# A change to a kernel

A Trainium2 kernel in raw Bass. Each change is traced through the code before it is run; then its result is given, and at the end why.

## The inputs

From the reference program:

~~~python
D_MODEL = 1024
BATCH = 1
SEQ = 512
DEPTH = 1
N_MEM = 256
Q_BLOCK = 128
RMS_EPS = 1e-6
NEG_INF = -1e30
ROPE_THETA = 10000.0
POS_OFFSET_MAX = 1024
DIFF_HEADS = 8
DIFF_HALF_DIM = 32
DIFF_V_DIM = 2 * DIFF_HALF_DIM
DIFF_QK_WIDTH = DIFF_HEADS * 2 * DIFF_HALF_DIM
DIFF_WIDTH = DIFF_HEADS * DIFF_V_DIM
MLA_HEADS = 8
MLA_Q_RANK = 256
MLA_KV_RANK = 128
MLA_NOPE_DIM = 64
MLA_ROPE_DIM = 32
MLA_QK_DIM = MLA_NOPE_DIM + MLA_ROPE_DIM
MLA_V_DIM = 64
MLA_WIDTH = MLA_HEADS * MLA_V_DIM
MIX_WIDTH = DIFF_WIDTH + MLA_WIDTH
IN_SPLITS = (DIFF_QK_WIDTH,
             2 * DIFF_QK_WIDTH,
             2 * DIFF_QK_WIDTH + DIFF_WIDTH,
             2 * DIFF_QK_WIDTH + DIFF_WIDTH + MLA_Q_RANK,
             2 * DIFF_QK_WIDTH + DIFF_WIDTH + MLA_Q_RANK + MLA_KV_RANK)
IN_PROJ_WIDTH = IN_SPLITS[-1] + MLA_ROPE_DIM
MEM_HEADS = 4
MEM_HEAD_DIM = 128
MEM_WIDTH = MEM_HEADS * MEM_HEAD_DIM
N_GROUPS = 4
EXPERTS_PER_GROUP = 8
N_EXPERTS = N_GROUPS * EXPERTS_PER_GROUP
def setup_inputs(seed=0):
    out = dict(first_inputs(seed))
    for name, value in second_inputs(seed + 1).items():
        if name != "x":
            out[name + "_2"] = value
    return out
def setup_inputs(seed=0):
    import zlib
    import numpy as np
    out = dict(_drawn_inputs(seed))
    spreads = {}
    factors = {'diff_lambda_q2': 3.245,
     'diff_lambda_k2': 7.009,
     'norm_cross_g': 8.0,
     'norm_mem_g': 5.101,
     'b_group_router': 5.846,
     'b_expert_router': 3.158,
     'ln_mix_2': 3.029,
     'ln_ffn_2': 2.937,
     'ln_mem_2': 8.0,
     'gdn_norm_2': 5.245,
     'swa_sinks_2': 35.524,
     'ln_kv_2': 8.0}
    for name, (base, spread) in spreads.items():
        noise = np.random.default_rng([zlib.crc32(name.encode()), seed]).standard_normal(out[name].shape)
        drawn = base * np.exp(spread * noise) if base else spread * noise
        out[name] = jnp.asarray(drawn.astype(out[name].dtype))
    for name, factor in factors.items():
        out[name] = (out[name] * factor).astype(out[name].dtype)
    return out
~~~

## The kernel

This version passes the check below. Parts that the changes do not touch are left out, as marked.

~~~python
import math
from collections import defaultdict
from contextlib import ExitStack
import concourse.bass as bass
import numpy as np
from concourse import mybir
F32 = mybir.dt.float32
F32R = mybir.dt.float32r
I32 = mybir.dt.int32
U32 = mybir.dt.uint32
ALU = mybir.AluOpType
ACT = mybir.ActivationFunctionType
AX_X = mybir.AxisListType.X
P = 128
S = 512
D = 1024
KT = D // P
QT = S // P
NMEM = 256
# ... lines 20 to 22 left out
MLA_HEADS, MLA_NOPE, MLA_ROPE, MLA_V = 8, 64, 32, 64
MLA_QK = MLA_NOPE + MLA_ROPE
MEM_HEADS, MEM_DH1, MEM_DH2 = 4, 128, 64
N_GROUPS, PER_GROUP = 4, 8
# ... lines 27 to 36 left out
ROW_W = D + 4
# ... lines 38 to 45 left out
RING, SPLIT, BANKS = 6, 3, 2
# ... lines 47 to 67 left out
for _n, _k in (("norm_mix", KT), ("norm_cross", KT), ("norm_mem", KT), ("norm_ffn", KT), ("ln_mem", KT),
               ("ln_mix0", KT), ("ln_mix1", KT), ("ln_ffn0", KT), ("ln_ffn1", KT), ("ln_kv", KT),
               ("ln_final", KT), ("mla_q", 2), ("mla_kv", 1), ("mla_out", 4), ("diff_out", 1),
               ("gdn_norm", 1), ("conv", 18 * CONV_K), ("sinks", SWA_HEADS), ("lam", 4 * DIFF_HALF),
               ("a_log", 1), ("dt", 1), ("router_b", 36), ("norm_final", KT)):
    VEC[_n] = (_w, _k)
# ... lines 74 to 81 stand in the diff
        STAGES += [("kv", 3, KT, P, S), ("swaq", 8, KT, P, S), ("out1", KT, KT, P, S)]
    for _p, _n in enumerate(FF_PARTS):
        STAGES += [(f"gu{_l}{_p}", 2 * _n, KT, P, S), (f"down{_l}{_p}", KT, _n, P, S)]
BASE = {}
_t = 0
for _s in STAGES:
    BASE[_s[0]] = _t
# ... lines 89 to 91 left out
TILE = [_s for _s in STAGES for _ in range(_s[1])]
# ... lines 93 to 100 left out
    def done(self, ins, name, label=None, by=1):
        ins.then_inc(self.sem(name), by)
        self.count[name] = self.count.get(name, 0) + by
        if label is not None:
            self.seen[name, label] = self.count[name]
# ... lines 106 to 109 left out
    def need(self, eng, name, label):
        self.wait(eng, name, self.plan[name, label])
# ... lines 112 to 114 left out
def program(nc, a, plan):
    with ExitStack() as ctx:
        ev = Events(nc, ctx, plan)
        done, need, step = ev.done, ev.need, ev.step
        at = [16512]
# ... lines 120 to 125 left out
        X, _ = place("x", [P, KT, S], F32)
        AR, ar_at = place("split_acts", [P, 32, S], F32R)
        AF, _ = place("split_acts_as_f32", [P, 32, S], F32, ar_at)
        WRAW, w_at = place("w_raw", [P, RING, 1024], F32)
        WH, _ = place("w_high", [P, SPLIT, 1024], F32R)
        WL, _ = place("w_low", [P, SPLIT, 1024], F32R)
        W_PLACES, _ = place("w_places", [P, RING + 2 * SPLIT, 1024], F32, w_at)
        H, h_at = place("h", [P, 8, S], F32)
        HR, _ = place("h_as_split", [P, 8, S], F32R, h_at)
        R_TILE = H[:, 7, :]
        SC, sc_at = place("scratch", [P, 2, S], F32)
        SCI, _ = place("scratch_as_int", [P, 2, S], I32, sc_at)
        G, g_at = place("g", [P, 24, S], F32)
        GR, _ = place("g_as_split", [P, 24, S], F32R, g_at)
        GI, _ = place("g_as_int", [P, 24, S], I32, g_at)
        CB, _ = place("consts", [P, CONST_W], F32)
        VB, _ = place("vectors", [P, VEC_W], F32)
        ROOTS, _ = place("roots", [P, 64], F32)
        LB, _ = place("lists", [P, LISTS_W], F32)
        COL, col_at = place("columns", [P, 96], F32)
        COLI, _ = place("columns_as_int", [P, 96], I32, col_at)
        COLU, _ = place("columns_as_uint", [P, 96], U32, col_at)
        pairs = [ctx.enter_context(nc.psum_tensor(f"ps_pair{i}", [P, 2, 512], F32)) for i in range(2)]
        ps_t = [ctx.enter_context(nc.psum_tensor(f"ps_turn{i}", [P, 512], F32)) for i in range(2)]
        ps_o, ps_m = (ctx.enter_context(nc.psum_tensor(n, [P, 512], F32)) for n in ("ps_out", "ps_shared"))
        ps_lin, ps_s = ([q[:, i, :] for i in range(2)] for q in pairs)
# ... lines 152 to 157 left out
        def vec(name, i=0, n=1, rows=slice(0, P)):
            o = VEC[name][0] + i
            return VB[rows, o:o + n]
# ... lines 161 to 166 left out
        evacuated = [ctx.enter_context(nc.semaphore(f"evacuated{i}")) for i in range(BANKS)]
        def wait_evac(eng, t):
            eng.wait_ge(evacuated[t % BANKS], t // BANKS + 1)
        def wait_stage_evac(eng, name, upto=None):
            last = BASE[name] + (STAGE_OF[name][1] if upto is None else upto) - 1
            for t in (last - 1, last):
                if t >= BASE[name]:
                    wait_evac(eng, t)
        def wait_products(eng, name):
            eng.wait_ge(tile_done, BASE[name] + STAGE_OF[name][1])
        def split_high(act, t):
            _, _, kt, m, _ = TILE[t]
# ... lines 179 to 183 left out
        def split_low(dve, t):
            _, _, kt, m, _ = TILE[t]
            dve.wait_ge(high_ready, t + 1)
            dve.tensor_tensor(WL[:, t % SPLIT, 0:kt * m], WRAW[:, t % RING, 0:kt * m],
                              WH[:, t % SPLIT, 0:kt * m].bitcast(F32), ALU.subtract).then_inc(low_ready, 1)
# ... lines 189 to 191 left out
        class Linear:
            def __init__(self, name, high, low, ready, take_act=None, take_dve=None, before=None, beside=None,
                         opening=None, middle=None, order=None, each=None):
# ... lines 195 to 206 left out
            def early(self, j, n0, n1):
# ... lines 208 to 215 left out
            def tensor_steps(self, pe, j, n0, n1):
                t = self.base + j
                if n0 == 0:
# ... lines 219 to 221 left out
                    if t >= BANKS:
                        wait_evac(pe, t - BANKS)
# ... lines 224 to 284 left out
        def taker(dest, waits=None):
            def take(act, j, t, out):
                if j == 0 and waits:
                    waits(act)
                act.wait_ge(tile_done, t + 1)
                act.copy(dest(j), out).then_inc(evacuated[t % BANKS], 1)
            return take
        def add_to_x(dve, j, t, out):
            dve.wait_ge(tile_done, t + 1)
            dve.tensor_tensor(X[:, j, :], X[:, j, :], out, ALU.add).then_inc(evacuated[t % BANKS], 1)
        held = []
        def claim(pe):
            while held:
                need(pe, *held.pop())
        ones_col = const("ones")[:, 0:1]
        class Norm:
            def __init__(self, name, kt, width, src, gain, dst, high, low, wait_src, wait_dst=None, scale=1.0 / D,
                         early=False, roots_of=None):
                self.name, self.kt, self.width, self.src = name, kt, width, src
                self.gain, self.dst, self.high, self.low = gain, dst, high, low
                self.wait_src, self.wait_dst, self.scale = wait_src, wait_dst, scale
# ... lines 306 to 312 stand in the diff
                    self.wait_tile(act, k)
                    done(act.activation(self.sq_tile(k), self.src(k), ACT.Square), "norm_act", (self.name, "sq", k))
                def vector(dve):
                    need(dve, "norm_act", (self.name, "sq", k))
                    if k:
                        step(dve, dve.tensor_tensor(self.sq_tile(0), self.sq_tile(0), self.sq_tile(k), ALU.add),
                             "norm_dve", (self.name, "sum"))
                return On(scalar=scalar, vector=vector)
            def root(self):
                return On(tensor=self.tensor_sum, scalar=self.scalar_root, vector=self.vector_root)
            def spread(self):
                return On(tensor=self.tensor_spread, scalar=self.scalar_high, vector=self.vector_out)
            def square(self, act, k):
                if k >= 2:
                    need(act, "norm_dve", (self.name, "part", k - 2))
                dst = H[:, 6, :] if k == 0 else H[:, 4 + k % 2, :]
                done(act.activation(dst, self.src(k), ACT.Square), "norm_act", (self.name, "sq", k))
# ... lines 330 to 337 left out
            def steps(self):
                return [On(scalar=self.scalar_squares, vector=self.vector_squares),
                        On(tensor=self.tensor_sum, scalar=self.scalar_root, vector=self.vector_root),
                        On(tensor=self.tensor_spread, scalar=self.scalar_high, vector=self.vector_out)]
            def scalar_squares(self, act):
# ... lines 343 to 345 left out
                if not self.early:
                    self.wait_src(act)
                    for k in range(self.kt):
                        if self.wait_tile:
                            self.wait_tile(act, k)
                        done(act.activation(self.sq[:, k * w:(k + 1) * w], self.src(k), ACT.Square),
# ... lines 352 to 358 stand in the diff
                    return
                for k in range(self.kt):
                    if k == 0 and self.wait_dst:
                        self.wait_dst(act)
                    need(act, "norm_dve", (self.name, "h", k))
# ... lines 364 to 380 left out
            def vector_root(self, dve):
                need(dve, "norm_act", (self.name, "root"))
                rs = ROOTS[:, self.at:self.at + self.columns]
                step(dve, dve.reciprocal(rs, rs), "norm_dve", (self.name, "rstd"))
            def vector_out(self, dve):
                w = self.width
                need(dve, "norm_pe", (self.name, "spread"))
                for k in range(self.kt):
# ... lines 389 to 395 stand in the diff
                if self.high is not None:
                    self.lower(dve, self.kt - 1)
            def vector(self, dve):
# ... lines 399 to 402 left out
            def lower(self, dve, k):
                need(dve, "norm_act", (self.name, "high", k))
                done(dve.tensor_tensor(self.low(k), self.dst(k), self.high(k).bitcast(F32), ALU.subtract),
# ... lines 406 to 418 stand in the diff
                if self.roots_of:
                    claim(pe)
# ... lines 421 to 430 stand in the diff
                self.tensor_spread(pe)
            def ready(self, k):
                return "norm_dve", (self.name, "low", k)
        def add_and_square(norm):
            def take_act(act, j, t, out):
                wait_evac(act, t)
                norm.square(act, j)
            def take_dve(dve, j, t, out):
                add_to_x(dve, j, t, out)
                if j:
                    norm.add_square(dve, j - 1)
            return take_act, take_dve
        class Split:
            def __init__(self, name, kt, src, high, low, waits):
                self.name, self.kt, self.src, self.high, self.low, self.waits = name, kt, src, high, low, waits
# ... lines 446 to 467 left out
            def ready(self, k):
                return "split_dve", (self.name, k)
        class Feed:
            def __init__(self, name, kt, src, gain, high, low, wait_src, wait_dst=None):
                self.name, self.kt, self.src, self.gain = name, kt, src, gain
                self.high, self.low, self.wait_src, self.wait_dst = high, low, wait_src, wait_dst
# ... lines 474 to 491 left out
            def ready(self, k):
                return "feed_dve", (self.name, k)
        class Deferred(Feed):
            def __init__(self, name, gain, high, low, wait_src):
                super().__init__(name, KT, lambda k: X[:, k, :], gain, high, low, wait_src)
# ... lines 497 to 506 left out
            def take_act(self, act, j, t, out):
# ... lines 508 to 510 left out
            def take_dve(self, dve, j, t, out):
# ... lines 512 to 515 left out
            def rest(self):
                def vector(dve):
                    self.lower(dve, KT - 1)
                    self.norm.add_square(dve, KT - 1)
                return On(scalar=lambda act: act.activation(ROOTS[:, 63:64], col(C_EPS), ACT.Sqrt), vector=vector)
# ... lines 521 to 531 left out
        def scaled(dest, by=None, waits=None):
            def take(dve, j, t, out):
                if waits:
                    waits(dve, j)
                dve.wait_ge(tile_done, t + 1)
                d = dest(j)
                if by and by(j) is not None:
                    dve.scalar_tensor_tensor(out=d, in0=out, scalar=by(j), in1=R_TILE, op0=ALU.mult,
                                             op1=ALU.mult).then_inc(evacuated[t % BANKS], 1)
                    return
                dve.tensor_tensor(d, out, R_TILE[0:d.shape[0], :], ALU.mult).then_inc(evacuated[t % BANKS], 1)
            return take
        class On:
            def __init__(self, tensor=None, scalar=None, vector=None, gpsimd=None, sync=None):
                nothing = lambda eng: None
                self.tensor, self.scalar, self.vector = tensor or nothing, scalar or nothing, vector or nothing
                self.gpsimd, self.sync = gpsimd or nothing, sync or nothing
# ... lines 549 to 579 left out
        class Attention:
            def __init__(self, name, heads, kind, scale, scores, probs, turned, pv, out, wait_scores, wait_v,
                         next_tile, wait_out=None, per_tile=2, outs=None, after=None, lazy=False):
                self.outs, self.after, self.beside, self.wait_values = outs or (ps_o, ps_m), after, {}, {}
# ... lines 584 to 618 left out
            def bank(self, m):
                return self.banks[m % len(self.banks)]
            def number(self, n):
                self.u0[n] = turns["n"]
                turns["n"] += len(self.groups[n][2])
            def turns_of(self, n):
                return self.u0[n] + len(self.groups[n][2]) - 1
            def gap(self, n):
                here = lambda k: 0 <= k < len(self.groups)
                if here(n - 2):
                    self.number(n - 2)
                def tensor(pe):
                    if here(n):
                        if n % PER_PAIR == 0:
                            self.wait_scores(pe, n // PER_PAIR)
                        self.pe_scores(pe, n)
                    if here(n - 2):
                        self.pe_turn(pe, n - 2)
                    if here(n - 3):
                        self.pe_values(pe, n - 3)
                def scalar(act):
                    if here(n - 2):
                        self.act_turn(act, n - 2)
                    if here(n - 3):
                        self.act_out(act, n - 3)
                    if here(n):
                        self.act_exp(act, n)
                def vector(dve):
                    if here(n - 1):
                        self.dve_probs(dve, n - 1)
                    if here(n):
                        self.dve_max(dve, n)
                return On(tensor=tensor, scalar=scalar, vector=vector)
# ... lines 652 to 672 left out
            def tensor(self, pe):
# ... lines 674 to 681 left out
                for n in range(len(self.groups)):
# ... lines 683 to 687 left out
                    for stage in self.beside.get(n, ()):
                        stage.tensor(pe)
                self.pe_values(pe, len(self.groups) - 1)
                held.append(self.last)
                scores_read.append(self.last)
# ... lines 693 to 699 stand in the diff
                    lhs, rhs = self.scores(h, i, r)
                    done(pe.matmul(self.member(self.bank(m), j, w), lhs, rhs, start=True, stop=True,
                                   skip_group_check=True), "att_pe", ("scores", m, j))
            def pe_turn(self, pe, n):
# ... lines 704 to 713 left out
            def pe_values(self, pe, n):
                _, _, turns_, closes = self.groups[n]
                for h in closes:
# ... lines 717 to 721 left out
                    pe.wait_ge(ev.sem("turn_act"), plan["turn_act", self.turns_of(n)])
# ... lines 723 to 747 left out
            def act_exp(self, act, n):
# ... lines 749 to 755 left out
                elif self.after:
                    act.wait_ge(ev.sem("turn_pe"), plan["turn_pe", self.after.turns_of(len(self.after.groups) - 2 + n)])
# ... lines 758 to 793 left out
            def dve_max(self, dve, n):
# ... lines 795 to 805 left out
                for j in range(a_):
                    need(dve, "att_pe", ("scores", m, j))
                    part = self.member(self.bank(m), j, w)
# ... lines 809 to 812 left out
            def dve_probs(self, dve, n):
# ... lines 814 to 820 left out
                part = lambda j: self.member(self.prob(n), j, w)
# ... lines 822 to 845 left out
        class HeadNorm:
            def __init__(self, name, tiles, src, parts, scale, finish, wait_src, scratch, wait_tile=None, banks=None):
                banks = banks or (ps_m, ps_o)
# ... lines 849 to 857 left out
            def square(self, k):
                def scalar(act):
                    if k == 0:
                        self.wait_src(act)
                    if self.wait_tile:
                        self.wait_tile(act, k)
                    if k >= 2:
                        need(act, "hn_pe", (self.name, "sum", k - 2))
                    done(act.activation(self.scratch[:, k % 2, :], self.src(k), ACT.Square), "hn_act",
                         (self.name, "sq", k))
                return On(scalar=scalar)
# ... lines 869 to 885 left out
            def spread(self, k):
                def tensor(pe):
                    need(pe, "hn_dve", (self.name, "rstd"))
                    if k >= self.ring:
                        need(pe, "hn_dve", (self.name, k - self.ring))
                    w = P // self.parts
                    for q in range(self.parts):
                        c = self.parts * k + q
                        last = pe.matmul(self.bank(k)[q * w:(q + 1) * w, :],
                                         ident[0:self.rows, c:c + 1].to_broadcast([self.rows, w]), self.root,
                                         start=True, stop=True)
                    done(last, "hn_pe", (self.name, "spread", k))
                    if k == self.tiles - 1:
                        held.append(("hn_dve", (self.name, k)))
                def vector(dve):
                    need(dve, "hn_pe", (self.name, "spread", k))
                    self.finish(dve, k, self.bank(k)[:, :], (self.name, k))
                return On(tensor=tensor, vector=vector)
            def steps(self):
                return ([f(k) for k in range(self.tiles) for f in (self.square, self.sum)] + [self.roots()]
                        + [self.spread(k) for k in range(self.tiles)])
        def g(k, n=None):
            return G[:, k, :] if n is None else G[:, k:k + n, :]
        def load_waits(eng, *names):
            for n in names:
                ev.wait(eng, "ld_" + n, 16)
# ... lines 912 to 954 left out
            def part(self, n):
                return On(scalar=lambda act: self.part_scalar(act, n), vector=lambda dve: self.part_vector(dve, n))
# ... lines 957 to 1015 left out
                held.append(("rope_dve", (self.name, "swap", len(self.tiles) - 1)))
# ... lines 1017 to 1032 left out
                    done(dve.tensor_tensor(x, x, self.cos[r, :], ALU.mult), "rope_dve", (self.name, "cos", k))
# ... lines 1034 to 1044 left out
                    done(dve.tensor_tensor(SC[r, k % 2, :], ps_m[r, :], self.sin[r, :], ALU.mult), "rope_dve",
                         (self.name, "swap", k))
                    done(dve.tensor_tensor(x, x, self.cos[r, :], ALU.mult), "rope_dve", (self.name, "cos", k))
# ... lines 1048 to 1052 left out
                done(dve.tensor_tensor(x, x, SC[0:self.rows, k % 2, :], ALU.add), "rope_dve", (self.name, k))
        hi = lambda k: AR[:, k, :]
        lo = lambda k: AR[:, 8 + k, :]
        x_tile = lambda k: X[:, k, :]
        h_tile = lambda k: H[:, k, :]
        fl = []
# ... lines 1059 to 1066 left out
        early = On(vector=early_vector)
# ... lines 1068 to 1088 left out
        n_cq.sq_tile = lambda k: H[:, 4 + k, :]
        n_cq.total = H[:, 4, :]
# ... lines 1091 to 1093 left out
        n_ckv.sq_tile = lambda k: H[:, 6, :]
        n_ckv.total, n_ckv.at = H[:, 6, :], 4
# ... lines 1096 to 1105 left out
        last_head = lambda att: (lambda e: need(e, *att.last))
# ... lines 1107 to 1111 left out
        diff.banks = pairs[1:]
        diff_v = []
        def turn_values(c):
            diff_v.append(Transposes(f"diff_v{c}", [
                ([(AF[:, 16 + c % 2, i * P:(i + 1) * P], i * P) for i in range(QT)],
                 (G[:, 8:12, c * P:(c + 1) * P], lambda b: b[:, :].rearrange("p (i d) -> p i d", d=P)), None)],
                wait_first=lambda e: wait_evac(e, BASE["in"] + at_in[8 + c])))
            diff.wait_values[2 * c] = lambda pe: need(pe, "turn_act", diff_v[c].t0)
            return diff_v[c]
        beside, middle, k_beside, k_middle = (defaultdict(list) for _ in range(4))
        beside[0] += [early, On(scalar=early_scalar)]
        beside[1] += [On(vector=lambda dve: distances(dve, 2, QT)), On(vector=angles_m.angles), On(vector=early_lambda)]
        first = at_in[8]
        places = [side[j] for j in range(first, 15) for side in (middle, beside)] + [k_middle[0], k_beside[0]]
        for n, here in enumerate(places):
# ... lines 1127 to 1151 left out
        fl.append(Linear("in", hi, lo, n_mix.ready, None, scaled(in_dest, in_scale, in_waits), beside=beside,
                         middle=middle, opening=n_mix))
        ROPED = AF[:, 5, :]
        keys_at = [g(0), g(1), g(4), g(5), AF[:, 16, :], AF[:, 17, :], AF[:, 6, :], AF[:, 7, :]]
        def kpe_tile(dve):
            wait_evac(dve, BASE["kpe"])
# ... lines 1158 to 1160 left out
        fl.append(Linear("kpe", hi, lo, None, None, scaled(lambda j: G[0:MLA_ROPE, 15, :]), beside=k_beside,
                         middle=k_middle))
        def rope_waits(pe, k):
            if k:
                wait_evac(pe, BASE["uq"] + k - 1)
# ... lines 1166 to 1169 left out
        def values_and_keys(h):
            turn = Transposes(f"mla_v{h}", [
# ... lines 1172 to 1174 left out
                wait_first=lambda e: (wait_evac(e, BASE["ukv"] + h), need(e, "mla_dve", "kpe")))
# ... lines 1176 to 1183 left out
        for j, rope, gap in ((1, 0, 1), (2, 1, 0), (3, 2, 1), (4, 3, 0), (5, 4, 1), (6, 5, 0), (7, None, 1)):
# ... lines 1185 to 1189 left out
        for j, rope, head, gap in ((0, 6, None, 0), (1, None, 0, 1), (2, 7, 1, 0), (3, None, 2, 1), (4, 8, 3, 0),
                                   (5, None, 4, 1), (6, None, 5, 0), (7, None, 6, 0)):
# ... lines 1192 to 1205 left out
        fl.append(Linear("ukv", lambda k: GR[:, 22, :], lambda k: GR[:, 23, :], n_ckv.ready,
                         taker(lambda h: keys_at[h], ukv_free), beside=kv_beside))
        fl.append(values_and_keys(7))
        mla = Attention("mla", MLA_HEADS, "causal", MLA_QK ** -0.5,
# ... lines 1210 to 1222 stand in the diff
        ROOT_COLS, SUM_COLS = ROOTS[:, 24:56], COL[:, 64:96]
        class DiffNorm:
            def square(self, k):
                def scalar(act):
                    need(act, "att_act", ("out", diff.o0 + k))
                    if k >= 2:
                        need(act, "hn_pe", ("diff", "sum", k - 2))
                    done(act.activation(AF[:, 20 + k % 2, :], h_tile(k), ACT.Square), "hn_act", ("diff", "sq", k))
                return On(scalar=scalar)
# ... lines 1232 to 1244 left out
                step(dve, dve.tensor_tensor(SUM_COLS, SUM_COLS, SUM_COLS, ALU.mult), "hn_dve")
# ... lines 1246 to 1254 left out
            def spread(self, k):
                def tensor(pe):
                    need(pe, "hn_dve", ("diff", k - 1) if k else "rstd")
                    for i in range(QT):
                        for q in range(2):
                            c = 24 + 8 * i + 2 * k + q
                            last = pe.matmul(ps_m[64 * q:64 * q + 64, i * P:(i + 1) * P],
                                             ROOTS[:, c:c + 1].to_broadcast([P, 64]), ident, start=True, stop=True)
                    done(last, "hn_pe", ("diff", "spread", k))
                    if k == 3:
                        held.append(("hn_dve", ("diff", k)))
                return On(tensor=tensor)
            def finish(self, k):
                def vector(dve):
                    need(dve, "hn_pe", ("diff", "spread", k))
                    diff_gain(dve, k, ps_m[:, :], ("diff", k))
                return On(vector=vector)
        head_norm = DiffNorm()
        out_hi = lambda k: AR[:, k if k < 4 else 4 + k, :]
        out_lo = lambda k: AR[:, (4, 5, 18, 19)[k] if k < 4 else 8 + k, :]
        s_diff = Split("diff", 4, h_tile, out_hi, out_lo, None)
        s_diff.wait_each = lambda e, k: need(e, "hn_dve", ("diff", k))
# ... lines 1277 to 1283 stand in the diff
        square = lambda k: On(scalar=n_mo.part(k).scalar)
        added = lambda k: On(vector=n_mo.part(k).vector)
        at_group = [
            [head_norm.square(0)],
            [head_norm.sum(0), head_norm.square(1)],
            [head_norm.sum(1), head_norm.square(2)],
            [head_norm.sum(2), head_norm.square(3)],
            [head_norm.sum(3), square(0)],
            [On(vector=head_norm.totals)],
            [On(scalar=head_norm.roots)],
            [On(vector=head_norm.inverse), added(0)],
            [head_norm.spread(0), square(1)],
            [head_norm.finish(0), head_norm.spread(1), added(1)],
            [head_norm.finish(1), high(0), head_norm.spread(2)],
            [head_norm.finish(2), low(0), high(1), head_norm.spread(3)],
# ... lines 1299 to 1336 stand in the diff
                          h_tile, lambda e: wait_stage_evac(e, "memq"), lambda e: None, BASE["memo"],
                          per_tile=1,
                          wait_out=lambda e: (wait_products(e, "memkv"), wait_products(e, "memq")))
        fl.append(cross)
        s_cross = Split("cross", 4, h_tile, hi, lo, last_head(cross))
        fl.append(s_cross)
        mem2_in = H[:, 0:4, :].rearrange("p k (a s) -> p (k a) s", a=2)
        n_mem2 = Norm("mem2", KT, NMEM, lambda k: raw1[:, k, :], lambda k: vec("ln_mem", k),
                      lambda k: mem2_in[:, k, :], None, None,
                      lambda e: (load_waits(e, "mem2"), need(e, *s_cross.ready(3))))
        n_mem2.sq = n_mem2.total = H[:, 0:4, :].rearrange("p k s -> p (k s)")
# ... lines 1348 to 1354 left out
        ROWS = wide_g[:, 4 * S:4 * S + QT * ROW_W].rearrange("p (i w) -> p i w", w=ROW_W)
# ... lines 1356 to 1369 left out
        LG = G[:, 1, 0:QT * 36].rearrange("p (t c) -> p t c", c=36)
# ... lines 1371 to 1389 left out
        SQ = lambda half: ROOTS[:, 16 + 4 * half:20 + 4 * half]
        RSTD = ROWS[:, :, D:D + 1]
# ... lines 1392 to 1415 left out
        def router_gain(dve):
            load_waits(dve, "router", "vec")
            step(dve, dve.tensor_tensor(RW, RW, vec("norm_ffn", 0, KT).unsqueeze(2).to_broadcast([P, KT, 36]),
                                        ALU.mult), "route_dve", "gain")
        def logits_of(k):
            def tensor(pe):
# ... lines 1422 to 1424 left out
                wait_evac(pe, BASE["memo"] + k)
# ... lines 1426 to 1431 left out
        def rows_turn(half, tiles):
            def tensor(pe):
                for k in range(4 * half, 4 * half + 4):
                    wait_evac(pe, BASE["memo"] + k)
# ... lines 1436 to 1485 left out
        def router_vector(dve):
            st = lambda ins, label=None: step(dve, ins, "route_dve", label)
            ts, tt = dve.tensor_scalar, dve.tensor_tensor
            wide = lambda f, n: f.to_broadcast([P, QT, n])
            each = lambda name: listed(name).unsqueeze(1).to_broadcast([P, QT, LISTS[name][1]])
            need(dve, "rows_act", ("sq", 1, QT - 1))
            st(tt(SQ(0), SQ(0), SQ(1), ALU.add), "sums")
            need(dve, "rows_act", "std")
            st(dve.reciprocal(RSTD, SQ(0).unsqueeze(2)), "rstd")
            need(dve, "route_pe", "logits")
            st(tt(LG, ps_logits[:, 0:QT * 36].rearrange("p (t c) -> p t c", c=36), wide(RSTD, 36), ALU.mult), "taken")
            st(tt(LG, LG, vec("router_b", 0, 36).unsqueeze(1).to_broadcast([P, QT, 36]), ALU.add))
            def first_top(dest, values, top, down, n):
                st(dve.tensor_reduce(top, values, AX_X, ALU.max))
                st(tt(dest, values, wide(top, n), ALU.is_equal))
# ... lines 1501 to 1503 left out
            groups = LG[:, :, 0:N_GROUPS]
# ... lines 1505 to 1573 left out
        for at_, stage in zip((0, 2, 4), n_mem2.steps()):
# ... lines 1575 to 1635 left out
        def loads_before(piece):
            r = place_of[piece]
            return sum(1 for q in range(r % RING_X, r, RING_X) if queue[q][0] is not None)
        def wait_piece(pe, b, p):
# ... lines 1640 to 1647 stand in the diff
                         14: lambda: need(sp, "rows_pe", (1, QT - 1))}
                if r in first:
                    first[r]()
            elif queue[r - RING_X][0] is None:
# ... lines 1652 to 1654 left out
        def load_piece(sp, r, extras=None):
# ... lines 1656 to 1744 left out
        def mem2_take(act, i):
# ... lines 1746 to 1751 left out
            act.copy(dest, ps_lin[i % 2][:, 0:NMEM]).then_inc(mem2_taken, 1)
# ... lines 1753 to 2000 left out
        fl.append(On(tensor=moe_tensor, scalar=moe_scalar, vector=moe_vector, gpsimd=moe_gpsimd))
# ... lines 2002 to 2091 left out
            st(dve.tensor_tensor(ss2, ss2, r1, ALU.mult), "scaled")
# ... lines 2093 to 2109 left out
        fl.append(On(tensor=combine_tensor, scalar=combine_scalar, vector=combine_vector))
# ... lines 2111 to 2230 left out
        att_mem0.banks = pairs[1:]
# ... lines 2232 to 2659 left out
        beside, middle = defaultdict(list), defaultdict(list)
# ... lines 2661 to 2671 left out
        at_tile(0, ba_rows, mix0_roots, ba_cols, On(scalar=gates_scalar, vector=gates_vector))
        at_tile(1, On(tensor=sums_tensor, scalar=sums_scalar, vector=sums_vector))
# ... lines 2674 to 2681 left out
        at_tile(9, key_norm(4, ps_o, mem0_out(0)), On(tensor=lambda pe: need(pe, *key_squared(3))),
                att_mem0.summed(2), att_mem0.weighed(3))
        at_tile(10, key_norm(5, ps_o, key_squared(4)), att_mem0.turned_over(3))
        at_tile(11, att_mem0.summed(3), On(scalar=key_roots_scalar, vector=key_roots_vector))
# ... lines 2686 to 2708 left out
        steps = [On(tensor=gdnin_read), decay(2, ps_lin, lambda q: ("c_dve", ("kq", 0, q))),
                 products(1, lambda q: ("c_dve", ("kq", 0, q))), products(2, lambda q: ("c_dve", ("R", 0, LEVELS - 1, q))),
                 solved(0), rows_in(1, "KG", ps_lin, lambda q: ("c_dve", ("e", 2, q))), turned_root(1),
                 rows_in(1, "VR", ps_lin, lambda q: ("c_dve", ("KG", 1, q))), turned_root(2), next_state(0),
                 gate_silu(0), gate_silu(1)]
# ... lines 2714 to 2751 left out
        def swiglu(l, n, following, hidden_hi, hidden_lo, beside=None):
# ... lines 2753 to 2874 left out
        N_PAIRED = 2 * len(HEAD_PAIRS)
# ... lines 2876 to 2887 left out
        class HeadPairs:
# ... lines 2889 to 2901 left out
            def gap(self, n):
                here = lambda k: 0 <= k < N_PAIRED
                def tensor(pe):
                    if here(n):
                        self.pe_scores(pe, n)
                    if here(n - 2):
                        self.pe_turn(pe, n - 2)
                    if here(n - 3):
                        self.pe_values(pe, n - 3)
                def scalar(act):
                    if here(n - 2):
                        self.act_turn(act, n - 2)
                    if here(n - 3):
                        self.act_out(act, n - 3)
                    if here(n):
                        self.act_exp(act, n)
                def vector(dve):
                    if here(n):
                        self.dve_max(dve, n)
                    if here(n - 1):
                        self.dve_probs(dve, n - 1)
                    if here(n - 3):
                        self.dve_out(dve, n - 3)
                return On(tensor=tensor, scalar=scalar, vector=vector)
# ... lines 2926 to 2941 left out
            def dve_max(self, dve, n):
# ... lines 2943 to 2951 left out
                for r in range(2):
                    dve.wait_ge(pair_scored, 4 * n + 3 + r)
                    for a_ in range(2):
                        part, h = self.score(r, a_), 2 * c + r
# ... lines 2956 to 2972 left out
            def dve_probs(self, dve, n):
                total, inverse = self.cols(n, 8), self.cols(n, 16)
# ... lines 2975 to 3035 left out
        beside, middle = defaultdict(list), defaultdict(list)
# ... lines 3037 to 3039 left out
        for n, here in enumerate(gaps):
# ... lines 3041 to 3046 left out
        def swaq_dve(dve, j, t, out):
            if j >= 2:
                take_cos(dve, g(3 + j), j, t, out)
            else:
                dve.wait_ge(tile_done, t + 1)
                dve.tensor_tensor(g(11 + j), out, R_TILE, ALU.mult).then_inc(evacuated[t % BANKS], 1)
# ... lines 3053 to 3060 left out
        n_final = Norm("final", KT, S, x_tile, lambda k: vec("ln_final", k), x_tile, None, None, x_ff1,
                       early=True)
        swiglu(1, n_ff1, n_final, hi2, lo2)
        fl.append(n_final)
        def load_tile(sp, t):
            name, _, kt, m, _ = TILE[t]
# ... lines 3067 to 3070 left out
            sp.dma_start(WRAW[:, t % RING, 0:kt * m], a["w_" + name][n]).then_inc(w_loaded[t % RING], 16)
# ... lines 3072 to 3106 left out
        def _(pool):
            done(pool.dma_start(GI[:, 16, :], a["pos"].partition_broadcast(P)), "ld_pos", by=16)
            done(pool.dma_start(COLI[:, 40:44], a["pos_col"]), "ld_posc", by=16)
            need(pool, "rope_dve", ("mla_q", MLA_HEADS))
            wait_products(pool, "ukv")
# ... lines 3112 to 3118 stand in the diff
                stage.gpsimd(pool)
            need(pool, "c_act", ("square", QT - 1, 1))
            done(pool.dma_start(GI[:, 16, :], a["pos2"].partition_broadcast(P)), "ld_pos2", by=16)
        @block.tensor
# ... lines 3123 to 3140 left out
def _blocks(n, width=P, at=0):
# ... lines 3142 to 3186 left out
def _arrays(i):
# ... lines 3188 to 3215 left out
    for l in range(2):
        a[f"w_out{l}"] = _tiles(i["w_out_2"][l], _blocks(KT))
        at = 0
# ... lines 3219 to 3241 left out
~~~

## The check

Each version is built for the chip and then run in the instruction-level simulator with its race detector on. The run must end, and the outputs must be finite and agree with the reference within bounds. A version can fail by a data race, a semaphore race, a deadlock, NaN or inf, wrong values, a read of memory that it has not written, or a refusal by the build. The simulator fills memory that was never written with NaN and refuses most reads of bytes that still belong to an earlier tile. The race detector takes semaphore waits and drains, with what follows from them, as order. Queue order serves between TensorE's matmuls and transposes, except in the row-tile case below; on another engine it does not order a compute instruction's write after an earlier compute instruction's read, whatever the distance. It also counts as data races, when nothing orders them, two engines on one PSUM bank and 32-partition quadrant, reads included; two matmuls from different row tiles of one tiling mode into one bank and quadrant; and two Pool instructions in which different Q7 cores both read or both write the same 16 partitions, the cores being counted from each operand's start partition. A wait on an engine's compute instruction covers its earlier compute instructions. Most reads of SBUF or PSUM bytes last written under another tensor's name are refused, padding included.

## Change 1, to the kernel above

~~~diff
--- before.py
+++ after.py
@@ -74,8 +74,8 @@
     _w += _k
 VEC_W = _w
 STAGES = [("in", 15, KT, P, S), ("kpe", 1, KT, MLA_ROPE, S), ("uq", MLA_HEADS, 2, MLA_QK, S),
-          ("ukv", MLA_HEADS, 1, P, S), ("out", KT, KT, P, S),
-          ("memkv", 8, KT, P, NMEM), ("memq", 4, KT, P, S), ("memo", KT, 4, P, S),
+          ("ukv", MLA_HEADS, 1, P, S), ("memkv", 8, KT, P, NMEM),
+          ("out", KT, KT, P, S), ("memq", 4, KT, P, S), ("memo", KT, 4, P, S),
           ("gdnin", 26, KT, P, S), ("out0", KT, KT, P, S)]
 for _l in range(2):
     if _l == 1:
@@ -306,7 +306,7 @@
                 self.early, self.roots_of, self.wait_tile = early, roots_of, None
                 self.sq = AF[:, 24:32, :].rearrange("p k s -> p (k s)")
                 self.total = H[:, 6, :] if early else self.sq
-                self.columns, self.at = width // P, 0
+                self.columns, self.at, self.bank = width // P, 0, ps_m
                 self.sq_tile = lambda k: self.sq[:, k * width:(k + 1) * width]
             def part(self, k):
                 def scalar(act):
@@ -352,7 +352,7 @@
                              "norm_act", (self.name, "sq", k))
             def scalar_root(self, act):
                 need(act, "norm_pe", (self.name, "sum"))
-                done(act.activation(ROOTS[:, self.at:self.at + self.columns], ps_m[:, self.at:self.at + self.columns], ACT.Sqrt,
+                done(act.activation(ROOTS[:, self.at:self.at + self.columns], self.bank[:, self.at:self.at + self.columns], ACT.Sqrt,
                                     bias=col(C_EPS), scale=self.scale), "norm_act", (self.name, "root"))
             def scalar_high(self, act):
                 if self.high is None:
@@ -389,7 +389,7 @@
                     if k == 0 and self.wait_dst:
                         self.wait_dst(dve)
                     done(dve.scalar_tensor_tensor(out=self.dst(k), in0=self.src(k), scalar=self.gain(k),
-                                                  in1=ps_m[:, 0:w], op0=ALU.mult, op1=ALU.mult),
+                                                  in1=self.bank[:, 0:w], op0=ALU.mult, op1=ALU.mult),
                          "norm_dve", (self.name, "h", k))
                     if self.high is not None and k:
                         self.lower(dve, k - 1)
@@ -406,13 +406,14 @@
                      "norm_dve", (self.name, "low", k))
             def tensor_sum(self, pe):
                 load_waits(pe, "const")
-                claim(pe)
+                if self.bank is ps_m:
+                    claim(pe)
                 if self.kt > 1:
                     need(pe, "norm_dve", (self.name, "sum"))
                 else:
                     need(pe, "norm_act", (self.name, "sq", 0))
                 for i in range(self.columns):
-                    last = pe.matmul(ps_m[:, self.at + i:self.at + i + 1], self.total[:, i * P:(i + 1) * P], ones_col,
+                    last = pe.matmul(self.bank[:, self.at + i:self.at + i + 1], self.total[:, i * P:(i + 1) * P], ones_col,
                                      start=True, stop=True)
                 done(last, "norm_pe", (self.name, "sum"))
             def tensor_spread(self, pe, held_by=None):
@@ -421,10 +422,11 @@
                 else:
                     need(pe, "norm_dve", (self.name, "rstd"))
                 for i in range(self.columns):
-                    last = pe.matmul(ps_m[:, i * P:(i + 1) * P], ROOTS[:, self.at + i:self.at + i + 1].to_broadcast([P, P]),
+                    last = pe.matmul(self.bank[:, i * P:(i + 1) * P], ROOTS[:, self.at + i:self.at + i + 1].to_broadcast([P, P]),
                                      ident, start=True, stop=True)
                 done(last, "norm_pe", (self.name, "spread"))
-                held.append(held_by or ("norm_dve", (self.name, "h", self.kt - 1)))
+                if self.bank is ps_m:
+                    held.append(held_by or ("norm_dve", (self.name, "h", self.kt - 1)))
             def tensor(self, pe):
                 if not self.roots_of:
                     self.tensor_sum(pe)
@@ -693,7 +695,7 @@
             def pe_scores(self, pe, n):
                 members, w, _, _ = self.groups[n]
                 m = self.m0 + n
-                before = m - (len(self.banks) if n >= len(self.banks) else 2)
+                before = m - (len(self.banks) if n >= len(self.banks) or self.after else 2)
                 for j, (h, i, r) in enumerate(members):
                     if before >= 0:
                         need(pe, "att_act", ("exp", before, sizes[before] - 1 if n < len(self.banks) else j | 1 if len(members) > 2 else j))
@@ -1210,13 +1212,11 @@
                         lambda h, i, r: (AF[0:96, 8 + h, i * P:(i + 1) * P], keys_at[h][0:96, 0:(i + 1) * P]),
                         probs4, (AF[:, 24:28, :], AF[:, 28:32, :], G[:, 8:12, :]),
                         causal_pv(lambda h, j: G[:, 12 + j, h * 64:(h + 1) * 64]), lambda o: h_tile(4 + o),
-                        lambda e: (need(e, "mla_act", "keys"), need(e, "rope_dve", ("mla_q", MLA_HEADS))),
-                        lambda e: None, BASE["out"],
+                        lambda e, c: (need(e, "mla_act", "keys"), need(e, "rope_dve", ("mla_q", MLA_HEADS))),
+                        lambda e: None, None,
                         wait_out=lambda e: need(e, "att_pe", ("values", diff.h0 + DIFF_HEADS - 1)),
                         outs=(ps_o,), after=diff, lazy=True)
-        for k in range(len(mla.groups)):
-            mla.number(k)
-            mla.beside[k] = []
+        mla.banks = pairs[1:]
         def diff_gain(dve, k, s, label):
             done(dve.scalar_tensor_tensor(out=h_tile(k), in0=h_tile(k), scalar=COL[:, 33:34], in1=s,
                                           op0=ALU.mult, op1=ALU.mult), "hn_dve", label)
@@ -1277,7 +1277,7 @@
         n_mo = Norm("mla_out", 4, S, lambda k: h_tile(4 + k), lambda k: vec("mla_out", k), lambda k: h_tile(4 + k),
                     lambda k: out_hi(4 + k), lambda k: out_lo(4 + k), None, scale=1.0 / S)
         n_mo.wait_tile = lambda e, k: need(e, "att_act", ("out", mla.o0 + k))
-        n_mo.sq_tile = lambda k: g((2, 3, 6, 7)[k])
+        n_mo.sq_tile = lambda k: (g(2), g(3), SC[:, 0, :], SC[:, 1, :])[k]
         n_mo.total = g(2)
         high = lambda k: On(scalar=s_diff.one(k).scalar)
         low = lambda k: On(vector=s_diff.one(k).vector)
@@ -1299,38 +1299,51 @@
             [head_norm.finish(3), low(1), high(2), square(2)],
             [low(2), high(3), added(2)],
             [low(3)]]
-        for k, stages in enumerate(at_group):
-            mla.beside[k + 1] += stages
-        fl += [mla, n_mo.part(3), n_mo.root(), n_mo.spread()]
-        n_cross = Norm("cross", KT, S, x_tile, lambda k: vec("norm_cross", k), h_tile, hi, lo,
-                       lambda e: wait_stage_evac(e, "out"),
-                       wait_dst=lambda e: (wait_products(e, "out")), early=True)
-        memv = lambda k0: G[:, k0:k0 + 4, :].rearrange("p k (a s) -> p (k a) s", a=2)
-        raw1 = memv(20)
-        mh = AR[:, 24:28, :].rearrange("p k (a s) -> p (k a) s", a=2)
-        ml = AR[:, 28:32, :].rearrange("p k (a s) -> p (k a) s", a=2)
+        memv = lambda f: f.rearrange("p k (a s) -> p (k a) s", a=2)
+        raw1, mh, ml = memv(G[:, 20:24, :]), memv(AR[:, 0:4, :]), memv(GR[:, 20:24, :])
         n_mem = Norm("mem", KT, NMEM, lambda k: raw1[:, k, :], lambda k: vec("norm_mem", k),
                      lambda k: raw1[:, k, :], lambda k: mh[:, k, :], lambda k: ml[:, k, :],
-                     lambda e: (load_waits(e, "mem"), last_head(mla)(e)))
-        n_mem.sq = n_mem.total = H[:, 0:4, :].rearrange("p k s -> p (k s)")
-        n_mem.wait_src = lambda e: (load_waits(e, "mem"), need(e, *n_mo.ready(3)), need(e, *s_diff.ready(3)))
-        mk = memv(8)
+                     lambda e: load_waits(e, "mem"))
+        n_mem.sq = n_mem.total = AF[:, 0:4, :].rearrange("p k s -> p (k s)")
+        n_mem.bank = ps_lin[(BASE["memkv"] + 1) % BANKS]
+        mem_squares, mem_root, mem_out = n_mem.steps()
+        mem_k, mem_v_rows = memv(G[:, 6:8, :]), memv(AF[:, 20:22, :])
+        mem_at = lambda j: mem_k[:, j, :] if j < 4 else mem_v_rows[:, j - 4, :]
+        MEM_FROM = 4
+        mla_gaps = [[mla.gap(n)] + (at_group[n - 3] if 0 <= n - 3 < len(at_group) else [])
+                    for n in range(len(mla.groups) + 3)]
+        mla_gaps[1].append(mem_squares)
+        mla_gaps[2].append(On(tensor=lambda pe: wait_stage_evac(pe, "ukv")))
+        mla_gaps[2].append(mem_root)
+        mla_gaps[3].append(mem_out)
+        fl += [stage for here in mla_gaps[:MEM_FROM] for stage in here]
+        mem_beside, mem_middle = defaultdict(list), defaultdict(list)
+        for n, here in enumerate(mla_gaps[MEM_FROM:]):
+            (mem_beside if n % 2 else mem_middle)[n // 2] += here
+        fl.append(Linear("memkv", lambda k: mh[:, k, :], lambda k: ml[:, k, :], n_mem.ready, taker(mem_at),
+                         beside=mem_beside, middle=mem_middle))
+        def handed_over(pe):
+            held.append(mla.last)
+        fl += [On(tensor=handed_over), n_mo.part(3), n_mo.root(), n_mo.spread()]
+        hi_q = lambda k: AR[:, 24 + k, :]
+        lo_q = lambda k: AR[:, (16, 17, 22, 23)[k], :] if k < 4 else GR[:, 4 + k, :]
+        n_cross = Deferred("cross", lambda k: vec("norm_cross", k), hi_q, lo_q, lambda e, k: wait_evac(e, BASE["out"] + k))
         def in_steps(norm, *tiles):
             out = defaultdict(list)
             for j, stage in zip(tiles, norm.steps()):
                 out[j].append(stage)
             return out
         fl.append(Linear("out", out_hi, out_lo, lambda k: s_diff.ready(k) if k < 4 else n_mo.ready(k - 4),
-                         *add_and_square(n_cross), beside=in_steps(n_mem, 0, 2, 4)))
-        fl.append(Linear("memkv", lambda k: mh[:, k, :], lambda k: ml[:, k, :], n_mem.ready,
-                         taker(lambda j: mk[:, j, :]), beside=in_steps(n_cross, 0, 0, 1)))
-        fl.append(Linear("memq", hi, lo, n_cross.ready, taker(lambda j: g(4 + j))))
+                         n_cross.take_act, n_cross.take_dve))
+        fl.append(n_cross.rest())
+        q_at = (4, 5, 14, 15)
         mem_v = Transposes("mem_v", [
-            ([(mk[:, 4 + c, i * P:(i + 1) * P], c * P) for c in range(4)], (g(12 + i), lambda b: b[:, :]), None)
+            ([(mem_v_rows[:, c, i * P:(i + 1) * P], c * P) for c in range(4)], (g(12 + i), lambda b: b[:, :]), None)
             for i in range(2)], wait_first=lambda e: wait_stage_evac(e, "memkv"))
+        fl.append(Linear("memq", hi_q, lo_q, n_cross.ready, None, scaled(lambda j: g(q_at[j])), opening=n_cross))
         fl.append(mem_v)
         cross = Attention("cross", MEM_HEADS, "full", MEM_DH1 ** -0.5,
-                          lambda h, i, r: (G[:, 4 + h, i * P:(i + 1) * P], mk[:, h, :]),
+                          lambda h, i, r: (G[:, q_at[h], i * P:(i + 1) * P], mem_k[:, h, :]),
                           probs4, (AF[:, 16:18, :], AF[:, 18:20, :]),
                           lambda h: (slice(0, P), [(G[:, 12 + j, h * P:(h + 1) * P], (j, 0, 0, S), j == 0, j == 1)
                                                    for j in range(2)]),
@@ -1640,8 +1653,8 @@
             pe.wait_ge(x_load[place_of[b, p] % RING_X], 16 * (loads_before((b, p)) + 1))
         def wait_place(sp, r, extras=None):
             if r < RING_X:
-                first = {0: lambda: wait_products(sp, "memkv"), 2: lambda: need(sp, *n_cross.ready(KT - 1)),
-                         3: lambda: wait_products(sp, "memq"), 5: lambda: need(sp, *cross.last),
+                first = {0: lambda: wait_products(sp, "memq"), 1: lambda: need(sp, "turn_act", mem_v.t0 + 1),
+                         2: lambda: wait_stage_evac(sp, "memq"), 5: lambda: need(sp, *cross.last),
                          6: lambda: sp.wait_ge(low_ready, MEMO_END - RING + 2),
                          7: lambda: sp.wait_ge(low_ready, MEMO_END - RING + 4),
                          8: lambda: sp.wait_ge(low_ready, MEMO_END), 9: lambda: wait_products(sp, "memo"),
@@ -3112,7 +3125,7 @@
             done(pool.dma_start(raw1, a["mem_t"]), "ld_mem", by=16)
             need(pool, *mla.last)
             done(pool.dma_start(RW, a["router_w"]), "ld_router", by=16)
-            need(pool, *n_mem.ready(KT - 1))
+            wait_products(pool, "memkv")
             done(pool.dma_start(raw1, a["mem2_t"]), "ld_mem2", by=16)
             moe_gpsimd(pool)
             for stage in chunk_steps:
~~~

### Trace

1. The diff, hunk by hunk.
   - `STAGES`: `memkv` moves ahead of `out`, so tile numbers and weight order change.
   - `Norm`: gains `self.bank`, default `ps_m`. The root, gain, sum and spread use it, and `claim`/`held` apply only to `ps_m`.
   - `pe_scores`: `before` uses `len(self.banks)` when `self.after` is set.
   - `mla`: `wait_scores` takes two arguments, `next_tile` is None, banks become `pairs[1:]`, and up-front numbering goes away.
   - `n_mo.sq_tile`: g(6), g(7) become SC 0 and 1.
   - Main hunk: `mh` goes to AR 0:4, `ml` to GR 20:24, and memory squares to AF 0:4. The norm bank is a `ps_lin` bank. Memory keys go to G 6:8 and values to AF 20:22. `mla` gaps run beside `memkv`, and `n_cross` becomes `Deferred`, with outputs in AR 24:32, 16, 17, 22, 23 and GR 8:12.
   - `wait_place` and the gpsimd block: later loads get new waits.

2. Tile numbers. The stages before `memkv` hold 15 + 1 + 8 + 8 = 32 tiles, so `BASE["memkv"]` = 32, its tiles are 32 to 39, and `out` starts at 40. `n_mem.bank = ps_lin[(BASE["memkv"] + 1) % BANKS]` is `ps_lin[33 % 2]`, bank 1. Its last earlier user is tile 31, the last of `ukv`. `mla_gaps[2]` runs `wait_stage_evac(pe, "ukv")`, covering tiles 30 and 31, before `mem_root`.
   Could tile 33 overwrite bank 1 before the norm's VectorE reads end? Tile 32 goes to bank 0 and consumes all eight k, the last through `n_mem.ready`, that is ("low", 7), which VectorE issues after `("h", 7)`. A wait on it covers the earlier VectorE reads. The bank closes.

3. Score banks. `mla.banks = pairs[1:]` has length 1, and `ps_lin` is pair 0, so scores and `memkv` outputs are on different banks. For n = 0, `before = m - 1` is diff's last group, and `diff.banks = pairs[1:]` as well. The wait takes `sizes[before] - 1`, its last exp. For n ≥ 1 it is the preceding `mla` group. Closed.
   The last gap has index len + 2, so `pe_values(n - 3)` reaches the last group. `gap` numbers group n − 2 as the gaps are constructed, and no other transposer is constructed between them. `mem_v` comes afterwards. Closed.

4. Memory norm operands. `raw1` is G 20:24 and `ml` is GR 20:24, the same bytes. `lower` computes `self.low(k)` from `self.dst(k)` and `self.high(k)` elementwise in place at identical addresses. The matmul then reads `ml` under the GR name that wrote it. GR 22 and 23 feed `ukv`, and the pool runs `wait_products(pool, "ukv")` ahead of loading `raw1`. Closed.
   The squares in AF 0:4 share bytes with `mh` (AR 0:4). `scalar_high` needs `("h", k)`, which follows the spread, which follows the sums that read those squares. Closed within the norm.

5. Who else writes AR 0:4 while `memkv` runs? The unchanged context gives `out_hi = lambda k: AR[:, k if k < 4 else 4 + k, :]`, so the split of the diff heads, `s_diff = Split("diff", 4, h_tile, out_hi, out_lo, None)`, writes AR 0, 1, 2, 3. The new `mh = memv(AR[:, 0:4, :])` occupies exactly these rows: mh[0], mh[1] are AR 0, and mh[6], mh[7] are AR 3. When do the writes run?

6. Placement by hand. `mla_gaps[n]` takes `at_group[n - 3]`. Counting `at_group`: index 0 is `square(0)`, 4 is `sum(3)`, 5 totals, 6 roots, 7 inverse, 8 `spread(0)`, 9 `finish(0)`, 10 `[head_norm.finish(1), high(0), head_norm.spread(2)]`, 11 with `high(1)`, 12 with `high(2)`, 13 with `high(3)`. So `high(0)` is in gap 13, `high(1)` in 14, `high(2)` in 15, `high(3)` in 16.
   `enumerate(mla_gaps[MEM_FROM:])` subtracts 4: gap 13 has n = 9, odd, giving `mem_beside[4]`. Gap 14 gives `mem_middle[5]`, gap 15 `mem_beside[5]`, and gap 16 `mem_middle[6]`.
   `memkv` has tiles j = 0 to 7, and every one contracts over KT = 8 with `lambda k: mh[:, k, :]`. Tiles 5, 6 and 7 still need AR 0 after `high(0)` is placed beside tile 4. The first trip (gap 4, middle of tile 0) harms nothing, and neither does gap 11 (n = 7, beside tile 3). Gap 13 is the first that does.

7. Does some wait hold `high(0)` back until `memkv` is finished? Its shown wait is `s_diff.wait_each = lambda e, k: need(e, "hn_dve", ("diff", k))`. That event comes from `finish(0)`, which needs `spread(0)`, issued in gap 11 on TensorE. It says nothing of tiles 5 to 7. The body of `Split.one` is left out. A wait there for the last `memkv` tile would put a ScalarE wait in the path of tile evacuations by `taker(mem_at)` on that same queue, and tile 7 could not get a bank. So no wait could make this layout sound.

8. Does something order TensorE's tile 5 reads against the ScalarE write? TensorE's score wait for gap 14 is on exp 13, which `gap(13)` places on ScalarE before `high(0)` of the same list. It does not cover the write. The wait on evacuation of tile j − 2 = 3 precedes it too. `spread(2)` and `spread(3)` wait on VectorE `finish`, not on `high`. Only the weight split (`high_ready` feeding `low_ready`) might link them, by a ScalarE instruction issued later than `high(0)`. Its position in `Linear` is left out, but SPLIT = 3 lets it run ahead of the tile.
   So the first half of tile 5 reading AR 0 is not ordered with the write by any printed line. `high(1)` to `high(3)` repeat the pattern into AR 1 to 3 around tiles 5 and 6. Where a later wait does order a read, for instance at tile 7, it orders it after the overwrite, and the value heads are built from diff activations: wrong values.

9. Remaining places. AF 20:22 for the value rows follows DiffNorm's scratch AF 20, 21. Its last TensorE read is `sum(3)` in gap 7, beside tile 1, and the ScalarE copy of tile 4 waits on `tile_done`, which is later on TensorE. Closed. G 6:8 is released by the move of `n_mo.sq_tile` to SC. `raw1` is reloaded for the second memory after `wait_products(pool, "memkv")`, the last reader of `ml`. Closed. ROOTS columns 0:2 of `n_mem` are rewritten by `n_mo`'s root only after a later TensorE sum. Closed.

10. Weighing. AR 0:4 carries two live contents: the memory activations until tile 39 ends, and diff's split halves from gap 13. The clash is certain in placement. An unordered ScalarE write against TensorE reads comes first, as a data race; wrong values follow if unseen split waits happen to order all these pairs.

Verdict before the run: it fails with a data race (chance of passing: 4 in 100).

### Result

The version failed with a data race.

~~~text
RaceCondition: Single-core race (core 0)
READ(split_acts_50) without proper synchronization with prior op WRITE(split_acts_50) which is Activation instruction #291, but this READ is only synchronized with Activation instructions through #285.
Prior Instruction I-12265 : ACT Activation wait:S[hn_dve]>=4 out=[dt.float32r@split_acts_50_set:[[16384, 128], [1, 512]]] in=[dt.float32@h_56_set:[[4096, 128], [1, 512]], 0, 1, 0] func=ActivationFunctionType.Copy  update:S[split_act]++1
Current Instruction I-2588 :  PE Matmult wait:S[evacuated1]>=18 out=[dt.float32@ps_pair0_set+512:[[1024, 128], [1, 256]]] in=[dt.float32r@split_acts_50_set:[[16384, 128], [1, 256]], dt.float32r@w_high_53_set+1024:[[3072, 128], [1, 128]]] start_tensor_calc=True stop_tensor_calc=False tile_size=(128, 128) tile_position=(0, 0) 
~~~

## Why change 1 failed

Another version passed the same check. Against the failing version:

~~~diff
--- before.py
+++ after.py
@@ -1270,7 +1270,7 @@
                     diff_gain(dve, k, ps_m[:, :], ("diff", k))
                 return On(vector=vector)
         head_norm = DiffNorm()
-        out_hi = lambda k: AR[:, k if k < 4 else 4 + k, :]
+        out_hi = lambda k: GR[:, 8 + k, :] if k < 4 else AR[:, 4 + k, :]
         out_lo = lambda k: AR[:, (4, 5, 18, 19)[k] if k < 4 else 8 + k, :]
         s_diff = Split("diff", 4, h_tile, out_hi, out_lo, None)
         s_diff.wait_each = lambda e, k: need(e, "hn_dve", ("diff", k))
@@ -1294,11 +1294,12 @@
             [On(vector=head_norm.inverse), added(0)],
             [head_norm.spread(0), square(1)],
             [head_norm.finish(0), head_norm.spread(1), added(1)],
-            [head_norm.finish(1), high(0), head_norm.spread(2)],
-            [head_norm.finish(2), low(0), high(1), head_norm.spread(3)],
-            [head_norm.finish(3), low(1), high(2), square(2)],
-            [low(2), high(3), added(2)],
-            [low(3)]]
+            [head_norm.finish(1), head_norm.spread(2)],
+            [head_norm.finish(2), head_norm.spread(3)],
+            [head_norm.finish(3), square(2)],
+            [high(0), high(1), added(2)],
+            [low(0), low(1), high(2), high(3)],
+            [low(2), low(3)]]
         memv = lambda f: f.rearrange("p k (a s) -> p (k a) s", a=2)
         raw1, mh, ml = memv(G[:, 20:24, :]), memv(AR[:, 0:4, :]), memv(GR[:, 20:24, :])
         n_mem = Norm("mem", KT, NMEM, lambda k: raw1[:, k, :], lambda k: vec("norm_mem", k),
@@ -1326,7 +1327,7 @@
             held.append(mla.last)
         fl += [On(tensor=handed_over), n_mo.part(3), n_mo.root(), n_mo.spread()]
         hi_q = lambda k: AR[:, 24 + k, :]
-        lo_q = lambda k: AR[:, (16, 17, 22, 23)[k], :] if k < 4 else GR[:, 4 + k, :]
+        lo_q = lambda k: AR[:, (16, 17, 22, 23, 6, 7)[k], :] if k < 6 else GR[:, (1, 3)[k - 6], :]
         n_cross = Deferred("cross", lambda k: vec("norm_cross", k), hi_q, lo_q, lambda e, k: wait_evac(e, BASE["out"] + k))
         def in_steps(norm, *tiles):
             out = defaultdict(list)
@@ -1504,7 +1505,7 @@
             need(dve, "rows_act", ("sq", 1, QT - 1))
             st(tt(SQ(0), SQ(0), SQ(1), ALU.add), "sums")
             need(dve, "rows_act", "std")
-            st(dve.reciprocal(RSTD, SQ(0).unsqueeze(2)), "rstd")
+            st(dve.reciprocal(ROWS[:, :, D:ROW_W], SQ(0).unsqueeze(2).to_broadcast([P, QT, ROW_W - D])), "rstd")
             need(dve, "route_pe", "logits")
             st(tt(LG, ps_logits[:, 0:QT * 36].rearrange("p (t c) -> p t c", c=36), wide(RSTD, 36), ALU.mult), "taken")
             st(tt(LG, LG, vec("router_b", 0, 36).unsqueeze(1).to_broadcast([P, QT, 36]), ALU.add))
~~~

The diff puts the memory activations `mh` in `AR[:, 0:4, :]`, read by all eight `memkv` tiles. `out_hi` still sends diff's first four high halves to AR 0 to 3, and `high(0)` now runs beside `memkv` tile 4.

The message names this pair. I-12265 is the ScalarE Copy from `h` into row 0 of `split_acts`, waiting only on hn_dve. I-2588 waits evacuated1>=18, so tile 35's evacuation. It is thus the opening matmul of tile 37, `memkv` j = 5. TensorE is ordered after Activation #285; the write is #291.

The deciding rule, from the task's check and visible in the message, is that only semaphore waits and drains order two engines. Previously `mh` lay in AR 24:28, away from `out_hi`.

Hunk 1 moves these halves to GR 8 to 11, curing the overlap. Hunk 2 delays `high`, likely because G 8:12 is also an `mla` probability buffer. Hunk 3 takes `lo_q` off GR 8 to 11. Hunk 4 also writes the three columns of `ROWS` after `RSTD`, likely for the check's rule on padding last written under another name; it plays no part in the reported pair.

The result would be wrong on a chip too. The Trainium skill's architecture page calls unsynchronised access to one memory a real hazard, and adding a wait before this read would only make it read diff data.

The trace in hindsight. The forecast was right, and for the reported cause. Steps 5, 6 and 8 decided it: the shared AR 0, `high(0)` in gap 13 beside tile 4, and the first half of tile 5 reading AR 0 not ordered with the write. The message confirms that pair, with tile 37 = 32 + 5 and evacuated1>=18 meaning tile 35.

Steps 7 and 8 rested on left-out lines (`Split.one`, `Linear`, the group list); the message shows the write's wait on hn_dve and settles that no weight-split wait covers the write. Step 10's later wrong values are not run.

To carry over. When a stage is moved to run beside another, list every row its operands occupy until its last tile and compare them with the destinations of all steps now placed beside it, including address lambdas that the diff leaves unchanged.
